# A change to a kernel

A Trainium2 kernel in Tile for eight cores. Each change is traced through the code before it is run; then its result is given, and at the end why.

## The inputs

From the reference program:

~~~python
D_MODEL = 1024
BATCH = 1
SEQ = 512
DEPTH = 1
GRID_W = 64
CTX_LEN = 256
MLA_HEADS = 8
QK_NOPE = 64
QK_ROPE = 32
QK_HEAD = QK_NOPE + QK_ROPE
V_HEAD = 64
Q_LORA = 256
KV_LORA = 128
AXIS_DIM = QK_ROPE // 2
ROPE_BASE = 10000.0
Q_BLOCK = 128
MLA_WIDTH = MLA_HEADS * V_HEAD
GMLP_GROUPS = 8
GMLP_GROUP_DIM = 64
GMLP_WIDTH = GMLP_GROUPS * GMLP_GROUP_DIM
CHUNK = 128
D_MIX = MLA_WIDTH + GMLP_WIDTH
KV_COLS = KV_LORA + QK_ROPE
Q_START = KV_COLS
U_START = KV_COLS + Q_LORA
V_START = U_START + GMLP_WIDTH
IN_COLS = V_START + GMLP_WIDTH
D_FF = 2816
N_MOD = 9
EPS = 1e-6
kernel_name = "hymba_mla_gmlp_macaron_dit_layer"
_drawn_inputs = setup_float32
def setup_float32(seed: int = 0) -> dict:
    key = jax.random.key(0)
    ks = jax.random.split(key, 26)
    f32 = jnp.float32
    def dense(k, shape, fan_in, gain=1.0):
        return jax.random.normal(k, shape, f32) * (gain * fan_in ** -0.5)
    def gain_vec(k, shape):
        return 1.0 + 0.02 * jax.random.normal(k, shape, f32)
    L = DEPTH
    return {
        "x": jax.random.normal(ks[0], (BATCH, SEQ, D_MODEL), f32),
        "c": jax.random.normal(ks[1], (BATCH, D_MODEL), f32),
        "ctx": jax.random.normal(ks[2], (BATCH, CTX_LEN, D_MODEL), f32),
        "c_ctx": jax.random.normal(ks[3], (D_MODEL,), f32),
        "w_ada": dense(ks[4], (L, D_MODEL, N_MOD * D_MODEL), D_MODEL, 0.5),
        "b_ada": 0.02 * jax.random.normal(ks[5], (L, N_MOD * D_MODEL), f32),
        "norm1_w": gain_vec(ks[6], (L, D_MODEL)),
        "ffn1_w1": dense(ks[7], (L, D_MODEL, D_FF), D_MODEL),
        "ffn1_w3": dense(ks[8], (L, D_MODEL, D_FF), D_MODEL),
        "ffn1_w2": dense(ks[9], (L, D_FF, D_MODEL), D_FF),
        "norm2_w": gain_vec(ks[10], (L, D_MODEL)),
        "w_in": dense(ks[11], (L, D_MODEL, IN_COLS), D_MODEL),
        "q_a_norm_w": gain_vec(ks[12], (L, Q_LORA)),
        "w_uq": dense(ks[13], (L, Q_LORA, MLA_HEADS * QK_HEAD), Q_LORA),
        "kv_a_norm_w": gain_vec(ks[14], (L, KV_LORA)),
        "w_ukv": dense(ks[15], (L, KV_LORA, MLA_HEADS * (QK_NOPE + V_HEAD)), KV_LORA),
        "q_norm_w": gain_vec(ks[16], (L, QK_HEAD)),
        "k_norm_w": gain_vec(ks[17], (L, QK_HEAD)),
        "v_norm_w": gain_vec(ks[18], (L, GMLP_GROUPS, GMLP_GROUP_DIM)),
        "w_s": dense(ks[19], (L, GMLP_GROUPS, CHUNK, CHUNK), CHUNK),
        "b_s": gain_vec(ks[20], (L, GMLP_GROUPS, CHUNK)),
        "w_out": dense(ks[21], (L, D_MIX, D_MODEL), D_MIX),
        "norm3_w": gain_vec(ks[22], (L, D_MODEL)),
        "ffn2_w1": dense(ks[23], (L, D_MODEL, D_FF), D_MODEL),
        "ffn2_w3": dense(ks[24], (L, D_MODEL, D_FF), D_MODEL),
        "ffn2_w2": dense(ks[25], (L, D_FF, D_MODEL), D_FF),
    }
def setup_float32(seed=0):
    import zlib
    import numpy as np
    out = dict(_drawn_inputs(seed))
    spreads = {}
    factors = {'ctx': 8.0,
     'c_ctx': 2.791,
     'b_ada': 2.837,
     'norm1_w': 8.0,
     'norm2_w': 8.0,
     'q_a_norm_w': 30.691,
     'w_uq': 2.962,
     'kv_a_norm_w': 35.809,
     'q_norm_w': 26.722,
     'k_norm_w': 30.375,
     'v_norm_w': 34.678,
     'b_s': 34.398,
     'norm3_w': 37.916}
    for name, (base, spread) in spreads.items():
        noise = np.random.default_rng([zlib.crc32(name.encode()), seed]).standard_normal(out[name].shape)
        drawn = base * np.exp(spread * noise) if base else spread * noise
        out[name] = __import__('jax').numpy.asarray(drawn.astype(out[name].dtype))
    for name, factor in factors.items():
        out[name] = (out[name] * factor).astype(out[name].dtype)
    return out
def setup_inputs():
    return {k: jnp.asarray(v).astype(jnp.bfloat16) for k, v in setup_float32(0).items()}
~~~

## The kernel

This version passes the check below.

~~~python
import numpy as np
import concourse.bass as bass
from concourse import mybir
BF = mybir.dt.bfloat16
F32 = mybir.dt.float32
FH = mybir.dt.float16
I32 = mybir.dt.int32
ALU = mybir.AluOpType
ACT = mybir.ActivationFunctionType
X = mybir.AxisListType.X
RG = [list(range(8))]
EPS = 1e-6
GSC = 1.0 / 64
RSS = 10.20185195878799
RSR, RSB, RSC = 2.5264356169986852, -1.675414360244762, 2.767891360046134
CORES = ("core_a", "core_b", "hbm")
def input_shard_spec():
    return {
        "ffn1_w1": (None, None, CORES),
        "ffn1_w3": (None, None, CORES),
        "ffn1_w2": (None, CORES, None),
        "ffn2_w1": (None, None, CORES),
        "ffn2_w3": (None, None, CORES),
        "ffn2_w2": (None, CORES, None),
        "w_uq": (None, None, CORES),
        "w_ukv": (None, None, CORES),
        "w_s": (None, CORES, None, None),
        "b_s": (None, CORES, None),
        "v_norm_w": (None, CORES, None),
    }
def rope_tables():
    rows = np.repeat(np.arange(8, dtype=np.float32), 64)
    cols = np.tile(np.arange(64, dtype=np.float32), 8)
    inv = (10000.0 ** (-np.arange(0, 16, 2, dtype=np.float32) / 16)).astype(np.float32)
    ar, ac = rows[:, None] * inv, cols[:, None] * inv
    ang = np.concatenate([ar, ar, ac, ac], axis=-1)
    sign = np.array(([-1.0] * 8 + [1.0] * 8) * 2, dtype=np.float32)
    cs = np.concatenate([np.cos(ang), np.sin(ang) * sign], axis=-1).astype(np.float32)
    return np.ascontiguousarray(cs.reshape(4, 128, 64).transpose(1, 0, 2))
PERM = [8 + i for i in range(8)] + list(range(8)) + [24 + i for i in range(8)] + [16 + i for i in range(8)]
SWAP = ((0, 8), (8, 0), (16, 24), (24, 16))
MT = [(0, 128), (128, 128), (256, 96)]
F = "fine"
def step(g):
    for v in g:
        if v is not F:
            return
def weave(main, *sides):
    for i, _ in enumerate(main):
        for start, g in sides:
            if i >= start:
                step(g)
def drain(*gens):
    live = list(gens)
    while live:
        live = [g for g in live if next(g, "end") != "end"]
def seq(*gens):
    for g in gens:
        yield from g
def pause(n):
    for _ in range(n):
        yield
def kernel(tc, ins, outs):
    nc = tc.nc
    with tc.manual_schedule(), \
            tc.sbuf_pool(name="sb", bufs=1) as sb, \
            tc.tile_pool(name="wk", bufs=2) as wk, \
            tc.tile_pool(name="dr", bufs=1, space=bass.MemoryType.DRAM) as dr, \
            tc.tile_pool(name="ps", bufs=2, space=bass.MemoryType.PSUM) as ps:
        body(tc, nc, ins, outs[0], sb, wk, dr, ps)
def body(tc, nc, ins, out, sb, wk, dr, ps):
    V, S, T, P, Q = nc.vector, nc.scalar, nc.tensor, nc.gpsimd, nc.sync
    def mk(name, shape, dt=BF):
        return sb.tile(shape, dt, name=name)
    def up_ps():
        return ps.tile([128, 2, 256], F32, tag="up", bufs=3, name="up")
    def dn_ps():
        return ps.tile([128, 512], F32, tag="dn", bufs=2, name="dn")
    def ms_ps(shape, dt=F32):
        return ps.tile(shape, dt, tag="ms", bufs=3, name="ms")
    mall1 = mk("mall1", [128, 8, 2, 2], F32)
    mall2 = mk("mall2", [128, 8, 7, 2], F32)
    rc1 = [mk(f"rc1_{c}", [128, 2, 8, 128], FH) for c in range(3)]
    rc2 = [mk(f"rc2_{c}", [128, 2, 8, 128]) for c in range(2)]
    rc3 = [mk(f"rc3_{c}", [128, 8, 128]) for c in range(4)]
    latA = [mk(f"latA{c}", [128, 2 if c == 0 else 4, 8, 32], FH) for c in range(3)]
    h2A = [mk(f"h2A{c}", [128, 8, 8, 32], FH) for c in range(2)]
    h3A = [mk(f"h3A{c}", [128, 8, 8, 32]) for c in range(2)]
    outS = [mk(f"outS{c}", [128, 1024]) for c in range(4)]
    shared = [mall1, mall2, *rc1, *rc2, *rc3, *latA, *h2A, *h3A, *outS]
    ccm = tc.collective(replica_groups=RG, shared_outs=[t[:] for t in shared], sems=len(shared))
    cc = ccm.__enter__()
    slot = {id(t): s for t, s in zip(shared, cc.sems)}
    def send(t, d, s, **kw):
        return cc.remote_dma_broadcast_einops(d, s, remote_sem=slot[id(t)], **kw)
    def arrive(t, n):
        cc.wait_inc(slot[id(t)], n, acquire=[t[:]])
    A2A = dict(rearrange="R (S p) (c e) -> S (c p) R e", sizes=dict(p=16, e=128))
    cvec = mk("cvec", [16, 128])
    nvec = mk("nvec", [24, 128])
    def ldvec(dst, i, n):
        a = ins[n]
        a = a.rearrange("(o d) -> o d", o=1) if len(a.shape) == 1 else a
        Q.dma_start(out=dst[i * 8:(i + 1) * 8, :], in_=a[0].rearrange("(t p) -> t p", p=128))
    ldvec(cvec, 0, "c")
    ldvec(cvec, 1, "c_ctx")
    tiny = mk("tiny", [1, 2], F32)
    V.memset(tiny[:], 0.0)
    def preload(func):
        S.activation(tiny[:, 1:2], tiny[:, 0:1], func)
    preload(ACT.Silu)
    spid = S.partition_id()
    wada = ins["w_ada"][0].rearrange("(k p) f -> p k f", p=128)
    wa1 = mk("wa1", [128, 8, 256])
    wa2 = wk.tile([128, 8, 896], BF, tag="big", bufs=1, name="wa2")
    S.dma_start(out=wa1[:], in_=wada[:, :, 0:2048].rearrange("p k (r f) -> r p k f", r=8)[bass.ds(spid, 1)].rearrange("r p k f -> (r p) k f"))
    bada1 = mk("bada1", [1, 256])
    bada2 = mk("bada2", [1, 896])
    S.dma_start(out=bada1[:], in_=ins["b_ada"][:, 0:2048].rearrange("o (r f) -> r o f", r=8)[bass.ds(spid, 1)].rearrange("r o f -> (r o) f"))
    identf = mk("identf", [128, 128], F32)
    V.memset(identf[:], 1.0)
    P.affine_select(out=identf[:], in_=identf[:], compare_op=ALU.is_equal, fill=0.0, base=0, pattern=[[-1, 128]], channel_multiplier=1)
    xt = [mk(f"xt{c}", [128, 2, 1024]) for c in range(3)]
    xsrc = [ins["ctx"][0], ins["x"][0][0:256], ins["x"][0][256:512]]
    def ldx(c):
        Q.dma_start(out=xt[c][:], in_=xsrc[c].rearrange("(t p) d -> p t d", p=128))
    ldx(0)
    for i, n in enumerate(["norm1_w", "norm2_w", "norm3_w"]):
        ldvec(nvec, i, n)
    w13 = [(mk("w1_1", [128, 8, 352])[:], mk("w3_1", [128, 8, 352])[:], mk("w2_1", [128, 3, 1024])[:])]
    def ldw(q, f, n):
        w = w13[f - 1][n]
        if n < 2:
            q.dma_start(out=w, in_=ins[f"ffn{f}_w{(1, 3)[n]}"][0].rearrange("(k p) f -> p k f", p=128))
        else:
            w2d = ins[f"ffn{f}_w2"][0]
            q.dma_start(out=w[:, 0:2, :], in_=w2d[0:256].rearrange("(k p) d -> p k d", p=128))
            q.dma_start(out=w[0:96, 2, :], in_=w2d[256:352])
    ldw(Q, 1, 0)
    scr = dr.tile([16, 1], F32, name="scr")
    gates = [0]
    def hold(ap):
        i = gates[0]
        gates[0] += 1
        Q.dma_start(out=scr[i:i + 1, :], in_=ap)
    ident = mk("ident", [128, 128])
    V.tensor_copy(ident[:], identf[:])
    identh = mk("identh", [128, 128], FH)
    V.tensor_copy(identh[:], identf[:])
    ones = mk("ones", [128, 64], FH)
    V.memset(ones[:], 1.0)
    hilo = mk("hilo", [1, 2, 2])
    V.memset(hilo[:, :, 0:1], 1.0)
    V.memset(hilo[:, :, 1:2], 0.0)
    scf = mk("scf", [128, 2, 8], F32)
    sc = mk("sc", [128, 8, 2, 2])
    def rsqrt(xs, shape, tag):
        y, z, u, w = (wk.tile(shape, F32, tag=tag + c, name=tag + c) for c in "yzuw")
        V.tensor_scalar(y[:].bitcast(I32), xs.bitcast(I32), -0.5, float(0x5F3759DF - 2**31), ALU.mult, ALU.add)
        yield F
        if len(shape) == 2:
            for i in range(shape[1]):
                V.scalar_tensor_tensor(z[:, i:i + 1], y[:, i:i + 1], y[:, i:i + 1], xs[:, i:i + 1], ALU.mult, ALU.mult)
        else:
            V.tensor_tensor(z[:], y[:], y[:], ALU.mult)
            yield F
            V.tensor_tensor(z[:], z[:], xs, ALU.mult)
        yield F
        V.scalar_tensor_tensor(u[:], z[:], RSB, z[:], ALU.add, ALU.mult)
        V.scalar_tensor_tensor(w[:], z[:], -RSR, y[:], ALU.add, ALU.mult)
        yield F
        V.scalar_tensor_tensor(y[:], u[:], RSC, w[:], ALU.add, ALU.mult)
        yield F
        return y
    pv = ms_ps([128, 40], BF)
    T.transpose(pv[:, 0:16], cvec[:], ident[0:16, 0:16])
    S.activation(scf[:], pv[:, 0:16].rearrange("p (v t) -> p v t", v=2), ACT.Silu)
    scv = sc[:].rearrange("p t v h -> p v t h")
    V.tensor_copy(scv[:, :, :, 0], scf[:])
    V.tensor_tensor(scv[:, :, :, 1], scf[:], scv[:, :, :, 0], ALU.subtract)
    nw = mk("nw", [128, 3, 8], F32)
    mloc1 = mk("mloc1", [128, 2, 2], F32)
    mloc2 = mk("mloc2", [128, 7, 2], F32)
    def ada(n, w, b, dst, mall):
        pm = ms_ps([128, n, 2, 2])
        for i in range(n):
            for k in range(8):
                T.matmul(pm[:, i], w[:, k, i * 128:(i + 1) * 128], sc[:, k], start=(k == 0), stop=False)
            T.matmul(pm[:, i], b[:, i * 128:(i + 1) * 128], hilo[:], start=False, stop=True)
            if i % 3 == 2:
                yield
        V.tensor_reduce(dst[:], pm[:], X, ALU.add)
        arrive(mall, send(mall, mall[:].rearrange("p r m v -> p r (m v)"), dst[:].rearrange("p m v -> p (m v)"), repeat="R p f -> S p R f"))
        yield
    drain(ada(2, wa1, bada1, mloc1, mall1))
    T.transpose(pv[:, 16:40], nvec[:], ident[0:24, 0:24])
    V.tensor_copy(nw[:], pv[:, 16:40].rearrange("p (m t) -> p m t", m=3))
    A1 = mk("A1", [128, 8, 2], F32)
    B1 = mk("B1", [128, 8, 2], F32)
    def mod(mall, i):
        return mall[:].rearrange("p r m v -> p (r m) v")[:, i * 8:(i + 1) * 8, :]
    def fill(n):
        w = up_ps()
        for _ in range(n):
            T.matmul(w[:, 0, :], identh[:], hT[0][:, 0, :], start=True, stop=True)
    held = []
    hT = [mk(f"hT{c}", [128, 8, 256], FH) for c in range(3)]
    xns = {}
    def pre_sq(ch):
        ss = wk.tile([128, 2], F32, tag="pss", name="pss")
        junk = wk.tile([128, 1024], BF, tag="pjunk", bufs=1, name="pjunk")
        S.activation(junk[:], xt[ch][:, 0, :], ACT.Square, accum_out=ss[:, 0:1])
        if ch == 0:
            junk2 = wk.tile([128, 1024], BF, tag="part", bufs=4, name="junk2")
            V.scalar_tensor_tensor(junk2[:], xt[ch][:, 1, :], 1.0, xt[ch][:, 1, :], ALU.mult, ALU.mult, accum_out=ss[:, 1:2])
        else:
            S.activation(junk[:], xt[ch][:, 1, :], ACT.Square, accum_out=ss[:, 1:2])
        return ss
    def pre_xn(ch, ss):
        m = wk.tile([128, 2], F32, tag="pm", name="pm")
        V.tensor_scalar(m[:], ss[:], RSS / 1024, RSS * EPS, ALU.mult, ALU.add)
        r = yield from rsqrt(m[:], [128, 2], "pn")
        xn = xt[ch][:].bitcast(FH)
        for t in range(2):
            V.tensor_scalar(xn[:, t, :], xt[ch][:, t, :], r[:, t:t + 1], None, ALU.mult)
        return xn
    def pre_tr(xn, q):
        pt = ms_ps([128, 4, 256], FH)
        for c in range(4):
            for t in range(2):
                T.transpose(pt[:, c, t * 128:(t + 1) * 128], xn[:, t, (q * 4 + c) * 128:(q * 4 + c + 1) * 128], identh[:])
        return pt
    def pre_mod(ch, pt, q):
        v = 1 if ch == 0 else 0
        for c in range(4):
            cc_ = q * 4 + c
            if q:
                V.tensor_scalar(hT[ch][:, cc_, :], pt[:, c, :], A1[:, cc_, v:v + 1], B1[:, cc_, v:v + 1], ALU.mult, ALU.add)
            else:
                S.activation(hT[ch][:, cc_, :], pt[:, c, :], ACT.Identity, bias=B1[:, cc_, v:v + 1], scale=A1[:, cc_, v:v + 1])
    def pre(ch):
        ss = pre_sq(ch)
        yield from pause(3)
        xn = yield from pre_xn(ch, ss)
        yield from pause(3)
        for q in range(2):
            pt = pre_tr(xn, q)
            pre_mod(ch, pt, q)
            yield
    def part_out(lhs_list, w_list, dt, pt, n, act=True):
        pd = dn_ps()
        for j, (l, w) in enumerate(zip(lhs_list, w_list)):
            T.matmul(pd[:], l, w[:, n * 512:(n + 1) * 512], start=(j == 0), stop=(j == len(lhs_list) - 1))
        if n == 0 or act:
            S.copy(pt[:, n * 512:(n + 1) * 512], pd[:])
        else:
            V.tensor_copy(pt[:, n * 512:(n + 1) * 512], pd[:])
    def ffn(f, rhs, dst):
        w1, w3, w2 = w13[f - 1]
        dt = FH if f == 1 else BF
        gs = []
        for j, (m0, m) in enumerate(MT):
            pu = up_ps()
            for a, w in ((0, w1), (1, w3)):
                for k in range(8):
                    T.matmul(pu[0:m, a, :], w[:, k, m0:m0 + m], rhs(k), start=(k == 0), stop=(k == 7))
                if a == 0:
                    yield
            s = wk.tile([128, 256], F32, tag="silu", bufs=2, name="silu")
            S.activation(s[0:m, :], pu[0:m, 0, :], ACT.Silu)
            g = wk.tile([128, 256], dt, tag=f"g{j}", bufs=2, name=f"g{j}")
            for t in range(2):
                V.scalar_tensor_tensor(g[0:m, t * 128:(t + 1) * 128].rearrange("m (r p) -> m r p", r=8),
                                       pu[0:m, 1, :].rearrange("m (r t p) -> m t r p", t=2, r=8)[:, t], GSC if f == 1 else 1.0,
                                       s[0:m, :].rearrange("m (r t p) -> m t r p", t=2, r=8)[:, t], ALU.mult, ALU.mult)
            gs.append(g)
            held.append(s)
            yield
        inc = 0
        for t in range(2):
            pt = wk.tile([128, 1024], dt, tag="part", bufs=4, name="part")
            for n in range(2):
                part_out([g[0:m, t * 128:(t + 1) * 128] for g, (_, m) in zip(gs, MT)],
                         [w2[0:m, j, :] for j, (_, m) in enumerate(MT)], dt, pt, n)
                if n == 1:
                    buf, ap, last = dst(t)
                    inc += send(buf, ap, pt[:], **A2A)
                    if last:
                        arrive(buf, inc)
                        inc = 0
                yield
    def ffn1(ch):
        return ffn(1, lambda k: hT[ch][:, k, :], lambda t: (rc1[ch], rc1[ch][:, t], t == 1))
    def ffn2(qc):
        return ffn(2, lambda k: h3A[qc][:, :, k, :], lambda t: (rc3[2 * qc + t], rc3[2 * qc + t][:], True))
    ss0 = pre_sq(0)
    ldw(S, 1, 1)
    hold(mloc1[0:1, 0, 0:1])
    spq = Q.partition_id()
    ldx(1)
    ldw(Q, 1, 2)
    Q.dma_start(out=wa2[:], in_=wada[:, :, 2048:9216].rearrange("p k (r f) -> r p k f", r=8)[bass.ds(spq, 1)].rearrange("r p k f -> (r p) k f"))
    Q.dma_start(out=bada2[:], in_=ins["b_ada"][:, 2048:9216].rearrange("o (r f) -> r o f", r=8)[bass.ds(spq, 1)].rearrange("r o f -> (r o) f"))
    ldx(2)
    xres = mk("xres", [128, 6, 128])
    for j in range(6):
        v = (ins["ctx"][0] if j < 2 else ins["x"][0]).rearrange("(h r t p) (c e) -> h t r c p e", r=8, p=16, t=2, e=128)
        v = v[0 if j < 2 else j // 2 - 1, j % 2]
        Q.dma_start(out=xres[:, j, :], in_=v[bass.ds(spq, 1)].rearrange("r c p e -> (r c) p e"))
    bmt = nc.inline_tensor(np.kron(np.ones((8, 8), np.float32), np.eye(16, dtype=np.float32)), name="bmt")
    Bm = mk("Bm", [128, 128], F32)
    Q.dma_start(out=Bm[:], in_=bmt[:])
    xn0 = xt[0][:].bitcast(FH)
    drain(pre_xn(0, ss0))
    pts = [pre_tr(xn0, q) for q in range(2)]
    V.scalar_tensor_tensor(A1[:], mod(mall1, 1), 1.0, nw[:, 0, :].unsqueeze(2).to_broadcast([128, 8, 2]), ALU.add, ALU.mult)
    V.tensor_copy(B1[:], mod(mall1, 0))
    for q in range(2):
        pre_mod(0, pts[q], q)
    pr1, ada2 = pre(1), ada(7, wa2, bada2, mloc2, mall2)
    weave(ffn1(0), (0, pr1), (7, ada2))
    drain(pr1)
    hold(held[2][0:1, 0:1])
    win = ins["w_in"][0].rearrange("(k p) f -> p k f", p=128)
    wlat = mk("wlat", [128, 8, 416])
    Q.dma_start(out=wlat[:], in_=win[:, :, 0:416])
    wukv = mk("wukv", [128, 128])
    Q.dma_start(out=wukv[:], in_=ins["w_ukv"][0])
    wuq = mk("wuq", [128, 2, 96])
    Q.dma_start(out=wuq[:], in_=ins["w_uq"][0].rearrange("(k p) f -> p k f", p=128))
    nrm = mk("nrm", [128, 3])
    Q.dma_start(out=nrm[:, 0:1], in_=ins["kv_a_norm_w"].rearrange("o p -> p o"))
    Q.dma_start(out=nrm[:, 1:3], in_=ins["q_a_norm_w"].rearrange("o (k p) -> p (o k)", p=128))
    qkn = mk("qkn", [96, 2])
    Q.dma_start(out=qkn[:, 0:1], in_=ins["q_norm_w"].rearrange("o p -> p o"))
    Q.dma_start(out=qkn[:, 1:2], in_=ins["k_norm_w"].rearrange("o p -> p o"))
    qkw = mk("qkw", [128, 2, 32])
    Q.dma_start(out=qkw[:, 0, :], in_=ins["q_norm_w"][0:1, 64:96].to_broadcast([128, 32]))
    Q.dma_start(out=qkw[:, 1, :], in_=ins["k_norm_w"][0:1, 64:96].to_broadcast([128, 32]))
    ipn = np.zeros((32, 64), np.float32)
    ipn[np.arange(32), np.arange(32)] = 1
    ipn[np.array(PERM), 32 + np.arange(32)] = 1
    ipt = nc.inline_tensor(ipn, name="ipt")
    ipf = mk("ipf", [32, 64], F32)
    Q.dma_start(out=ipf[:], in_=ipt[:])
    cst = nc.inline_tensor(rope_tables(), name="ropetab")
    cs = mk("cs", [128, 4, 64], F32)
    Q.dma_start(out=cs[:], in_=cst[:])
    wuv = mk("wuv", [128, 8, 2, 64])
    win_uv = win[:, :, 416:1440].rearrange("p k (a r e) -> r p k a e", a=2, e=64)
    for a in range(2):
        Q.dma_start(out=wuv[:, :, a, :], in_=win_uv[bass.ds(spq, 1), :, :, a, :].rearrange("r p k e -> (r p) k e"))
    wv = mk("wv", [128, 64])
    Q.dma_start(out=wv[:], in_=ins["v_norm_w"][0].to_broadcast([128, 64]))
    bs = mk("bs", [128, 1])
    Q.dma_start(out=bs[:], in_=ins["b_s"][0].rearrange("o p -> p o"))
    wsn = mk("wsn", [128, 128])
    Q.dma_start(out=wsn[:], in_=ins["w_s"][0, 0])
    wo = mk("wo", [128, 1024])
    wod = ins["w_out"][0].rearrange("(a r e) d -> r a e d", a=2, e=64)
    for a in range(2):
        Q.dma_start(out=wo[a * 64:(a + 1) * 64, :], in_=wod[bass.ds(spq, 1), a].rearrange("r e d -> (r e) d"))
    MN = ["G1c", "A2c", "B2c", "G1x", "A2x", "B2x", "G5", "A3", "B3", "G8"]
    MG = mk("MG", [128, 12, 128], F32)
    CM = mk("CM", [128, 12, 8], F32)
    def mods2():
        for i, (kind, m, v, a) in enumerate([("g", 0, 1, 0.5 / GSC), ("a", 2, 1, 1), ("b", 1, 1, 1.0), ("g", 0, 0, 0.5 / GSC), ("a", 2, 0, 1), ("b", 1, 0, 1.0),
                                             ("g", 3, 0, 1.0), ("a", 5, 0, 2), ("b", 4, 0, 1.0), ("g", 6, 0, 0.5)]):
            src = mod(mall2, m)[:, :, v]
            if kind == "a":
                P.tensor_scalar(CM[:, i, :], src, 1.0, None, ALU.add)
                P.tensor_tensor(CM[:, i, :], CM[:, i, :], nw[:, a, :], ALU.mult)
            else:
                P.tensor_scalar(CM[:, i, :], src, a, None, ALU.mult)
        yield
        for b, n in enumerate((4, 4, 2)):
            rep = wk.tile([128, 4, 8, 16], F32, tag="part", bufs=4, name="rep")
            P.tensor_copy(rep[:, 0:n].rearrange("e i c p -> e (i c) p"), CM[:, 4 * b:4 * b + n, :].rearrange("e i c -> e (i c)").unsqueeze(2).to_broadcast([128, 8 * n, 16]))
            yield
            pg = ms_ps([128, 4, 128])
            for i in range(n):
                T.matmul(pg[:, i, :], rep[:, i].rearrange("e c p -> e (c p)"), identf[:], start=True, stop=True)
            S.copy(MG[:, 4 * b:4 * b + n, :], pg[:, 0:n, :])
        yield
    def M(n):
        return MG[:, MN.index(n), :]
    def bc2(n):
        return M(n).unsqueeze(1).to_broadcast([128, 2, 128])
    lats = [mk(f"lat{c}", [128, 2 if c == 0 else 4, 32], FH) for c in range(3)]
    x1 = [mk(f"x1_{c}", [128, 2, 128], F32) for c in range(3)]
    x2 = [mk(f"x2_{c}", [128, 2, 128], F32) for c in range(2)]
    h2 = [mk(f"h2_{c}", [128, 8, 32], FH) for c in range(3)]
    h3 = [mk(f"h3_{c}", [128, 8, 32]) for c in range(2)]
    def reduce8(recv, idt):
        pr = ms_ps([128, 2, 128])
        for r in range(8):
            T.matmul(pr[:], idt[:], recv[:, :, r, :], start=(r == 0), stop=(r == 7))
        return pr
    def norm_T(x, A, B, dst, dt, idt, fills=False):
        ss = wk.tile([128, 2], F32, tag="ss", name="ss")
        junk = wk.tile([128, 128], BF, tag="junk", name="junk")
        for t in range(2):
            S.activation(junk[:], x[:, t, :], ACT.Square, accum_out=ss[:, t:t + 1])
        xa = wk.tile([128, 2, 128], F32, tag="xa", name="xa")
        V.tensor_tensor(xa[:], x, bc2(A), ALU.mult)
        yield from pause(2)
        if fills:
            fill(8)
        pst = ms_ps([128, 2])
        T.matmul(pst[:], Bm[:], ss[:], start=True, stop=True)
        if fills:
            fill(9)
        m = wk.tile([128, 2], F32, tag="m", name="m")
        V.tensor_scalar(m[:], pst[:], RSS / 1024, RSS * EPS, ALU.mult, ALU.add)
        yield F
        r = yield from rsqrt(m[:], [128, 2], "rn")
        hn = wk.tile([128, 2, 128], dt, tag="hn", name="hn")
        for t in range(2):
            V.scalar_tensor_tensor(hn[:, t, :], xa[:, t, :], r[:, t:t + 1], M(B), ALU.mult, ALU.add)
        yield from pause(2)
        pt = ms_ps([128, 2, 8, 16], dt)
        for t in range(2):
            T.transpose(pt[:, t].rearrange("e c p -> e (c p)"), hn[:, t, :], idt[:])
        if fills:
            fill(3)
        S.copy(dst.rearrange("e c (t p) -> e t c p", t=2), pt[:])
        yield
    def owner1(ch):
        v = "c" if ch == 0 else "x"
        pr = reduce8(rc1[ch], identh)
        V.tensor_tensor(x1[ch][:], pr[:], bc2("G1" + v), ALU.mult)
        yield F
        V.tensor_tensor(x1[ch][:], x1[ch][:], xres[:, 2 * ch:2 * ch + 2, :], ALU.add)
        yield F
        yield from norm_T(x1[ch][:], "A2" + v, "B2" + v, h2[ch][:], FH, identh, fills=ch == 2)
        ms = [(0, 128)] + ([] if ch == 0 else [(160, 128), (288, 128)]) + [(128, 32)]
        pl = ms_ps([128, 4, 32])
        for i, (o, m) in enumerate(ms):
            for k in range(8):
                T.matmul(pl[0:m, i, :], wlat[:, k, o:o + m], h2[ch][:, k, :], start=(k == 0), stop=(k == 7))
        n = len(ms)
        V.tensor_copy(lats[ch][:, 0:n - 1, :], pl[:, 0:n - 1, :])
        V.tensor_copy(lats[ch][0:32, n - 1, :], pl[0:32, n - 1, :])
        arrive(latA[ch], send(latA[ch], latA[ch][:], lats[ch][:], repeat="R e m p -> S e m R p"))
        if ch:
            arrive(h2A[ch - 1], send(h2A[ch - 1], h2A[ch - 1][:], h2[ch][:], repeat="R e c p -> S e c R p"))
        yield
    for l in lats:
        P.memset(l[:], 0.0)
    ow0 = seq(ada2, pause(2), mods2(), owner1(0))
    pr2 = pre(2)
    weave(ffn1(1), (0, ow0), (0, pr2))
    drain(pr2)
    ip = mk("ip", [32, 64], FH)
    nrmf = mk("nrmf", [128, 3], F32)
    wukvn = mk("wukvn", [128, 128], FH)
    wuqn = mk("wuqn", [128, 2, 128], FH)
    qk96 = mk("qk96", [96, 2], F32)
    TQ = mk("TQ", [128, 4, 64], F32)
    TK = mk("TK", [128, 4, 64], F32)
    wvf = mk("wvf", [128, 64], F32)
    bsf = mk("bsf", [128, 1], F32)
    wsT = mk("wsT", [128, 128])
    kT = mk("kT", [97, 768], FH)
    qT = mk("qT", [97, 512], FH)
    vaug = mk("vaug", [128, 6, 65])
    mixT = mk("mixT", [128, 512])
    negm = mk("negm", [128, 4, 97])
    sgp = mk("sgp", [128, 4, 128])
    def small():
        P.memset(kT[96:97, :], 1.0)
        P.memset(vaug[:], 1.0)
        P.memset(negm[:], 0.0)
        P.tensor_copy(ip[:], ipf[:])
        P.tensor_copy(nrmf[:], nrm[:])
        P.tensor_scalar(wukvn[:], wukv[:], nrmf[:, 0:1], None, ALU.mult)
        P.memset(qk96[:], 1.0)
        P.tensor_copy(qk96[0:64, :], qkn[0:64, :])
        P.tensor_scalar(qk96[:, 0:1], qk96[:, 0:1], float(96 ** -0.5), None, ALU.mult)
        yield
        for k in range(2):
            P.tensor_scalar(wuqn[:, k, 0:96], wuq[:, k, :], nrmf[:, k + 1:k + 2], None, ALU.mult)
        for (d, s) in SWAP:
            P.tensor_copy(wuqn[:, :, 96 + d:104 + d], wuqn[:, :, 64 + s:72 + s])
        for i, tb in ((1, TK), (0, TQ)):
            wp = mk(f"wp{i}", [128, 64], F32)
            P.tensor_copy(wp[:, 0:32], qkw[:, i, :])
            for (d, s) in SWAP:
                P.tensor_copy(wp[:, 32 + d:40 + d], qkw[:, i, s:s + 8])
            P.tensor_tensor(tb[:], cs[:], wp[:].unsqueeze(1).to_broadcast([128, 4, 64]), ALU.mult)
        yield
        P.tensor_copy(wvf[:], wv[:])
        P.tensor_copy(bsf[:], bs[:])
        pw = ms_ps([128, 128], BF)
        T.transpose(pw[:], wsn[:], ident[:])
        S.copy(wsT[:], pw[:])
        yield
    def head(ch):
        q = ch > 0
        nm = 4 if q else 2
        la = latA[ch][:].rearrange("e m r p -> e m (r p)")
        sq = wk.tile([128, 3, 256], BF, tag="sqL", name="sqL")
        S.activation(sq[:, 0:nm - 1, :], la[:, 0:nm - 1, :], ACT.Square)
        pk = ms_ps([128, 512])
        kv = pk[:, 0:256].rearrange("p (t f) -> p t f", t=2)
        pe = pk[:, 256:384].rearrange("p (t f) -> p t f", t=2)
        st = pk[:, 384:388].rearrange("p (j t) -> p j t", t=2)
        if q:
            pq = ms_ps([128, 512])
            qq = pq[:, 0:256].rearrange("p (t f) -> p t f", t=2)
        for t in range(2):
            sl = slice(t * 128, t * 128 + 128)
            T.matmul(kv[:, t, :], la[:, 0, sl], wukvn[:], start=True, stop=True)
            T.matmul(pe[:, t, :], la[0:32, nm - 1, sl], ip[:], start=True, stop=True)
            if q:
                for k in range(2):
                    T.matmul(qq[:, t, :], la[:, 1 + k, sl], wuqn[:, k, :], start=(k == 0), stop=(k == 1))
        for t in range(2):
            sl = slice(t * 128, t * 128 + 128)
            T.matmul(st[:, 0, t:t + 1], sq[:, 0, sl], ones[:, 0:1], start=True, stop=True)
            if q:
                for k in range(2):
                    T.matmul(st[:, 1, t:t + 1], sq[:, 1 + k, sl], ones[:, 0:1], start=(k == 0), stop=(k == 1))
        s2 = wk.tile([128, 2, 192], F32, tag="s2", name="s2")
        S.activation(s2[:, :, 0:64], kv[:, :, 0:64], ACT.Square)
        S.activation(s2[:, :, 64:96], pe[:, :, 0:32], ACT.Square)
        if q:
            S.activation(s2[:, :, 96:192], qq[:, :, 0:96], ACT.Square)
        kt = wk.tile([128, 2, 96], FH, tag="kt", name="kt")
        t1 = wk.tile([128, 2, 64], F32, tag="t1", name="t1")
        if q:
            V.tensor_tensor(t1[:], pe, TK[:, 2 * (ch - 1):2 * ch, :], ALU.mult)
            qt = wk.tile([128, 2, 96], FH, tag="qt", name="qt")
            t2 = wk.tile([128, 2, 64], F32, tag="t2", name="t2")
            V.tensor_tensor(t2[:], qq[:, :, 64:128], TQ[:, 2 * (ch - 1):2 * ch, :], ALU.mult)
            V.tensor_tensor(t1[:, :, 0:32], t1[:, :, 0:32], t1[:, :, 32:64], ALU.add)
            V.tensor_tensor(t2[:, :, 0:32], t2[:, :, 0:32], t2[:, :, 32:64], ALU.add)
        else:
            V.tensor_tensor(t1[:, :, 0:32], pe[:, :, 0:32], qkw[:, 1, :].unsqueeze(1).to_broadcast([128, 2, 32]), ALU.mult)
        yield F
        n = 4 if q else 3
        sm = wk.tile([128, 3, 2], F32, tag="sm", name="sm")
        XX = wk.tile([128, 4, 2], F32, tag="XX", name="XX")
        e = wk.tile([128, 6, 2], F32, tag="XE", name="XE")
        V.tensor_scalar(XX[:, 2, :], st[:, 0, :], RSS / 128, RSS * EPS, ALU.mult, ALU.add)
        V.tensor_scalar(e[:, 0, :], st[:, 0, :], RSS / 128 / 96, RSS * EPS / 96, ALU.mult, ALU.add)
        V.tensor_reduce(sm[:, 0, :], s2[:, :, 0:64], X, ALU.add)
        V.reciprocal(e[:, 1, :], e[:, 0, :])
        V.tensor_reduce(sm[:, 1, :], s2[:, :, 64:96], X, ALU.add)
        if q:
            V.tensor_scalar(e[:, 3, :], st[:, 1, :], RSS * EPS / 256, RSS * EPS * EPS, ALU.mult, ALU.add)
            V.tensor_reduce(sm[:, 2, :], s2[:, :, 96:192], X, ALU.add)
        V.scalar_tensor_tensor(e[:, 2, :], sm[:, 1, :], 96 * EPS, e[:, 0, :], ALU.add, ALU.mult)
        V.tensor_tensor(e[:, 4, :], sm[:, 0, :], e[:, 1, :], ALU.mult)
        V.tensor_scalar(e[:, 5, :], sm[:, 1, :], RSS / 96, RSS * EPS, ALU.mult, ALU.add)
        yield F
        V.scalar_tensor_tensor(XX[:, 0, :], sm[:, 0, :], RSS / 96, e[:, 2, :], ALU.mult, ALU.add)
        V.scalar_tensor_tensor(XX[:, 1, :], e[:, 4, :], (RSS / 96) ** 2, e[:, 5, :], ALU.mult, ALU.add)
        if q:
            V.scalar_tensor_tensor(XX[:, 3, :], sm[:, 2, :], RSS / 96, e[:, 3, :], ALU.mult, ALU.add)
        yield
        Y = yield from rsqrt(XX[:, 0:n, :], [128, n, 2], f"rh{n}")
        def sc2(i, w):
            return Y[:, i, :].unsqueeze(2).to_broadcast([128, 2, w])
        V.tensor_tensor(kt[:, :, 0:64], kv[:, :, 0:64], sc2(0, 64), ALU.mult)
        yield F
        V.tensor_tensor(kt[:, :, 64:96], t1[:, :, 0:32], sc2(1, 32), ALU.mult)
        yield F
        if q:
            V.tensor_tensor(qt[:, :, 0:64], qq[:, :, 0:64], sc2(3, 64), ALU.mult)
            yield F
            V.tensor_tensor(qt[:, :, 64:96], t2[:, :, 0:32], sc2(3, 32), ALU.mult)
        yield from pause(2)
        pT = ms_ps([96, 2, 128], FH)
        for t in range(2):
            T.transpose(pT[:, t, :], kt[:, t, :], identh[:])
        S.activation(kT[0:96, ch * 256:(ch + 1) * 256], pT[:].rearrange("p t f -> p (t f)"), ACT.Copy, scale=qk96[:, 1:2])
        if q:
            pT2 = ms_ps([96, 2, 128], FH)
            for t in range(2):
                T.transpose(pT2[:, t, :], qt[:, t, :], identh[:])
            V.tensor_scalar(qT[0:96, (ch - 1) * 256:ch * 256], pT2[:].rearrange("p t f -> p (t f)"), qk96[:, 0:1], None, ALU.mult)
        V.tensor_tensor(vaug[:, 2 * ch:2 * ch + 2, 0:64], kv[:, :, 64:128], sc2(2, 64), ALU.mult)
        yield
    def gmlp(qc):
        ha = h2A[qc][:].rearrange("e c r p -> e c (r p)")
        pu = dn_ps()
        uv = pu[:, 0:256].rearrange("p (t f) -> p t f", t=2)
        for t in range(2):
            for k in range(8):
                T.matmul(uv[:, t, :], ha[:, k, t * 128:t * 128 + 128], wuv[:, k, :, :].rearrange("p a e -> p (a e)"), start=(k == 0), stop=(k == 7))
        ge = wk.tile([128, 2, 128], F32, tag="ge", name="ge")
        S.activation(ge[:], uv, ACT.Gelu_apprx_tanh)
        s2 = wk.tile([128, 2, 64], F32, tag="gs2", name="gs2")
        S.activation(s2[:], ge[:, :, 64:128], ACT.Square)
        yield
        sm = wk.tile([128, 2], F32, tag="gsm", name="gsm")
        V.tensor_reduce(sm[:], s2[:], X, ALU.add)
        yield F
        V.tensor_scalar(sm[:], sm[:], RSS / 64, RSS * EPS, ALU.mult, ALU.add)
        yield F
        r = yield from rsqrt(sm[:], [128, 2], "rg")
        vn = wk.tile([128, 2, 64], BF, tag="vn", name="vn")
        for t in range(2):
            V.scalar_tensor_tensor(vn[:, t, :], ge[:, t, 64:128], r[:, t:t + 1], wvf[:], ALU.mult, ALU.mult)
        yield
        sp = pu[:, 256:384].rearrange("p (t f) -> p t f", t=2)
        for t in range(2):
            T.matmul(sp[:, t, :], wsT[:], vn[:, t, :], start=True, stop=True)
        for t in range(2):
            V.scalar_tensor_tensor(sgp[:, 2 * qc + t, 64:128], sp[:, t, :], bsf[:], ge[:, t, 0:64], ALU.add, ALU.mult)
        yield
    def ffn2_loads():
        big = wk.tile([128, 8704], BF, tag="big", bufs=1, name="big2")
        w13.append((big[:, 0:2816].rearrange("p (k f) -> p k f", k=8), big[:, 2816:5632].rearrange("p (k f) -> p k f", k=8),
                    big[:, 5632:8704].rearrange("p (k f) -> p k f", k=3)))
        for n in range(3):
            ldw(Q, 2, n)
            yield
    hold(x1[0][0:1, 0, 0:1])
    sm0, ow1 = seq(ow0, small(), pause(1), head(0)), owner1(1)
    weave(ffn1(2), (0, sm0), (3, ow1))
    drain(sm0, ow1)
    hold(x1[1][0:1, 0, 0:1])
    drain(ffn2_loads())
    preload(ACT.Gelu_apprx_tanh)
    h1g, g0g = head(1), gmlp(0)
    step(h1g)
    drain(owner1(2), h1g)
    mxs = wk.tile([128, 4, 2], F32, tag="mxs", bufs=1, name="mxs")
    def scores_old(qc, t):
        i = 2 * qc + t
        p1 = dn_ps()
        T.matmul(p1[:], qT[0:96, i * 128:(i + 1) * 128], kT[0:96, 0:512], start=True, stop=True)
        V.tensor_reduce(mxs[:, i, 0:1], p1[:], X, ALU.max)
    def scores_new(qc):
        p2 = up_ps()
        for t in range(2):
            i = 2 * qc + t
            T.matmul(p2[:, t, :], qT[0:96, i * 128:(i + 1) * 128], kT[0:96, 512:768], start=True, stop=True)
        V.tensor_reduce(mxs[:, 2 * qc:2 * qc + 2, 1], p2[:], X, ALU.max)
        V.tensor_reduce(negm[:, 2 * qc:2 * qc + 2, 96:97], mxs[:, 2 * qc:2 * qc + 2, :], X, ALU.max, negate=True)
    def put_max(qc):
        pm = ms_ps([97, 2, 128])
        for t in range(2):
            T.matmul(pm[:, t, :], negm[:, 2 * qc + t, :], ident[:], start=True, stop=True)
        S.copy(qT[96:97, qc * 256:(qc + 1) * 256], pm[96:97].rearrange("p t f -> p (t f)"))
    pTs = [wk.tile([128, 6, 256], BF, tag="pT", name="pT") for _ in range(2)]
    def expo(qc):
        qs = slice(qc * 256, (qc + 1) * 256)
        for j in range(3):
            pp = up_ps()
            for a in range(2):
                k = 2 * j + a
                T.matmul(pp[:, a, :], kT[:, k * 128:(k + 1) * 128], qT[:, qs], start=True, stop=True)
            S.activation(pTs[qc][:, 2 * j:2 * j + 2, :], pp[:], ACT.Exp)
    def values(qc):
        qs = slice(qc * 256, (qc + 1) * 256)
        po = ms_ps([128, 2, 65])
        for t in range(2):
            for k in range(6):
                T.matmul(po[:, t, :], pTs[qc][:, k, t * 128:(t + 1) * 128], vaug[:, k, :], start=(k == 0), stop=(k == 5))
        rs = wk.tile([128, 2], F32, tag="rs", name="rs")
        V.reciprocal(rs[:], po[:, :, 64])
        for t in range(2):
            V.tensor_scalar(sgp[:, 2 * qc + t, 0:64], po[:, t, 0:64], rs[:, t:t + 1], None, ALU.mult)
        fill(4)
        pm = ms_ps([128, 2, 128], BF)
        for t in range(2):
            T.transpose(pm[:, t, :], sgp[:, 2 * qc + t, :], ident[:])
        V.tensor_copy(mixT[:, qs].rearrange("m (t r p) -> m r t p", t=2, r=8), pm[:].rearrange("m a (r t p) -> m (a r) t p", r=4, t=2))
        fill(2)
    def project(qc):
        inc = 0
        for t in range(2):
            pt = wk.tile([128, 1024], BF, tag="part", bufs=4, name="part")
            for n in range(2):
                part_out([mixT[:, (2 * qc + t) * 128:(2 * qc + t + 1) * 128]], [wo[:]], BF, pt, n, act=False)
            inc += send(rc2[qc], rc2[qc][:, t], pt[:], **A2A)
        arrive(rc2[qc], inc)
    def owner2(qc):
        pr = reduce8(rc2[qc], ident)
        V.tensor_tensor(x2[qc][:], pr[:], bc2("G5"), ALU.mult)
        yield F
        V.tensor_tensor(x2[qc][:], x2[qc][:], x1[qc + 1][:], ALU.add)
        yield from norm_T(x2[qc][:], "A3", "B3", h3[qc][:], BF, ident, fills=qc == 0)
        arrive(h3A[qc], send(h3A[qc], h3A[qc][:].rearrange("e r c p -> e r (c p)"), h3[qc][:].rearrange("e c p -> e (c p)"), repeat="R p f -> S p R f"))
        yield
    for t in range(2):
        scores_old(0, t)
    drain(g0g)
    h2g, g1g = head(2), gmlp(1)
    next(h2g)
    next(g1g)
    preload(ACT.Exp)
    fill(8)
    drain(h2g)
    scores_new(0)
    scores_old(1, 0)
    put_max(0)
    scores_old(1, 1)
    scores_new(1)
    expo(0)
    put_max(1)
    expo(1)
    values(0)
    drain(g1g)
    project(0)
    values(1)
    project(1)
    preload(ACT.Silu)
    def owner3(i):
        qc, t = i // 2, i % 2
        pr = ms_ps([128, 128])
        for r in range(8):
            T.matmul(pr[:], ident[:], rc3[i][:, r, :], start=(r == 0), stop=(r == 7))
        o = wk.tile([128, 128], F32, tag="o", name="o")
        V.tensor_tensor(o[:], pr[:], M("G8"), ALU.mult)
        ob = wk.tile([128, 128], BF, tag="ob", name="ob")
        V.tensor_tensor(ob[:], o[:], x2[qc][:, t, :], ALU.add)
        arrive(outS[i], send(outS[i], outS[i][:].rearrange("q (c e) -> q c e", c=8), ob[:], repeat="R (c p) e -> S (R p) c e", sizes=dict(p=16, e=128)))
        ov = out[0].rearrange("(h r t p) d -> h t r p d", r=8, t=2, p=16)[qc, t]
        Q.dma_start(out=ov, in_=outS[i][:])
        yield
    drain(owner2(0), owner2(1))
    drain(ffn2(0))
    ow3 = seq(owner3(0), owner3(1))
    weave(ffn2(1), (4, ow3))
    drain(ow3)
    drain(owner3(2))
    drain(owner3(3))
    ccm.__exit__(None, None, None)
~~~

## The check

Each version is built for the chip and then run in the instruction-level simulator with its race detector on. The run must end, and the outputs must be finite and agree with the reference within bounds. A version can fail by a data race, a semaphore race, a deadlock, NaN or inf, wrong values, a read of memory that it has not written, or a refusal by the build. The simulator fills memory that was never written with NaN and refuses most reads of bytes that still belong to an earlier tile. Tile gives a tile its slot at its first write; tiles of one tag take their slots in the order in which the code first writes them, while other ready work may be reordered; a deadlock over slots is found when the kernel is built. The race detector takes semaphore waits and drains, with what follows from them, as order. Queue order serves between TensorE's matmuls and transposes, except in the row-tile case below; on another engine it does not order a compute instruction's write after an earlier compute instruction's read, whatever the distance. It also counts as data races, when nothing orders them, two engines on one PSUM bank and 32-partition quadrant, reads included; two matmuls from different row tiles of one tiling mode into one bank and quadrant; and two Pool instructions in which different Q7 cores both read or both write the same 16 partitions, the cores being counted from each operand's start partition. A wait on an engine's compute instruction covers its earlier compute instructions. Most reads of SBUF or PSUM bytes last written under another tensor's name are refused, padding included.

## Change 1, to the kernel above

~~~diff
--- before.py
+++ after.py
@@ -360,6 +360,13 @@
     wod = ins["w_out"][0].rearrange("(a r e) d -> r a e d", a=2, e=64)
     for a in range(2):
         Q.dma_start(out=wo[a * 64:(a + 1) * 64, :], in_=wod[bass.ds(spq, 1), a].rearrange("r e d -> (r e) d"))
+    def ffn2_loads():
+        hold(CM[0:1, 0, 0:1])
+        big = wk.tile([128, 8704], BF, tag="big", bufs=1, name="big2")
+        w13.append((big[:, 0:2816].rearrange("p (k f) -> p k f", k=8), big[:, 2816:5632].rearrange("p (k f) -> p k f", k=8),
+                    big[:, 5632:8704].rearrange("p (k f) -> p k f", k=3)))
+        for n in range(3):
+            ldw(Q, 2, n)
     MN = ["G1c", "A2c", "B2c", "G1x", "A2x", "B2x", "G5", "A3", "B3", "G8"]
     MG = mk("MG", [128, 12, 128], F32)
     CM = mk("CM", [128, 12, 8], F32)
@@ -372,6 +379,7 @@
                 P.tensor_tensor(CM[:, i, :], CM[:, i, :], nw[:, a, :], ALU.mult)
             else:
                 P.tensor_scalar(CM[:, i, :], src, a, None, ALU.mult)
+        ffn2_loads()
         yield
         for b, n in enumerate((4, 4, 2)):
             rep = wk.tile([128, 4, 8, 16], F32, tag="part", bufs=4, name="rep")
@@ -442,6 +450,8 @@
         V.tensor_copy(lats[ch][:, 0:n - 1, :], pl[:, 0:n - 1, :])
         V.tensor_copy(lats[ch][0:32, n - 1, :], pl[0:32, n - 1, :])
         arrive(latA[ch], send(latA[ch], latA[ch][:], lats[ch][:], repeat="R e m p -> S e m R p"))
+        if ch == 1:
+            yield
         if ch:
             arrive(h2A[ch - 1], send(h2A[ch - 1], h2A[ch - 1][:], h2[ch][:], repeat="R e c p -> S e c R p"))
         yield
@@ -610,23 +620,15 @@
         for t in range(2):
             V.scalar_tensor_tensor(sgp[:, 2 * qc + t, 64:128], sp[:, t, :], bsf[:], ge[:, t, 0:64], ALU.add, ALU.mult)
         yield
-    def ffn2_loads():
-        big = wk.tile([128, 8704], BF, tag="big", bufs=1, name="big2")
-        w13.append((big[:, 0:2816].rearrange("p (k f) -> p k f", k=8), big[:, 2816:5632].rearrange("p (k f) -> p k f", k=8),
-                    big[:, 5632:8704].rearrange("p (k f) -> p k f", k=3)))
-        for n in range(3):
-            ldw(Q, 2, n)
-            yield
-    hold(x1[0][0:1, 0, 0:1])
-    sm0, ow1 = seq(ow0, small(), pause(1), head(0)), owner1(1)
+    sm0, ow1 = seq(ow0, small()), owner1(1)
     weave(ffn1(2), (0, sm0), (3, ow1))
-    drain(sm0, ow1)
-    hold(x1[1][0:1, 0, 0:1])
-    drain(ffn2_loads())
+    drain(sm0)
+    drain(ow1)
+    drain(head(0))
+    h1g, g0g, g1g, o2g = head(1), gmlp(0), gmlp(1), owner1(2)
+    step(h1g)
     preload(ACT.Gelu_apprx_tanh)
-    h1g, g0g = head(1), gmlp(0)
-    step(h1g)
-    drain(owner1(2), h1g)
+    drain(o2g, h1g)
     mxs = wk.tile([128, 4, 2], F32, tag="mxs", bufs=1, name="mxs")
     def scores_old(qc, t):
         i = 2 * qc + t
@@ -644,18 +646,20 @@
         pm = ms_ps([97, 2, 128])
         for t in range(2):
             T.matmul(pm[:, t, :], negm[:, 2 * qc + t, :], ident[:], start=True, stop=True)
-        S.copy(qT[96:97, qc * 256:(qc + 1) * 256], pm[96:97].rearrange("p t f -> p (t f)"))
+        dst, src = qT[96:97, qc * 256:(qc + 1) * 256], pm[96:97].rearrange("p t f -> p (t f)")
+        if qc == 0:
+            S.copy(dst, src)
+        else:
+            V.tensor_copy(dst, src)
     pTs = [wk.tile([128, 6, 256], BF, tag="pT", name="pT") for _ in range(2)]
-    def expo(qc):
+    def expo(qc, j):
         qs = slice(qc * 256, (qc + 1) * 256)
-        for j in range(3):
-            pp = up_ps()
-            for a in range(2):
-                k = 2 * j + a
-                T.matmul(pp[:, a, :], kT[:, k * 128:(k + 1) * 128], qT[:, qs], start=True, stop=True)
-            S.activation(pTs[qc][:, 2 * j:2 * j + 2, :], pp[:], ACT.Exp)
+        pp = up_ps()
+        for a in range(2):
+            k = 2 * j + a
+            T.matmul(pp[:, a, :], kT[:, k * 128:(k + 1) * 128], qT[:, qs], start=True, stop=True)
+        S.activation(pTs[qc][:, 2 * j:2 * j + 2, :], pp[:], ACT.Exp)
     def values(qc):
-        qs = slice(qc * 256, (qc + 1) * 256)
         po = ms_ps([128, 2, 65])
         for t in range(2):
             for k in range(6):
@@ -664,7 +668,8 @@
         V.reciprocal(rs[:], po[:, :, 64])
         for t in range(2):
             V.tensor_scalar(sgp[:, 2 * qc + t, 0:64], po[:, t, 0:64], rs[:, t:t + 1], None, ALU.mult)
-        fill(4)
+    def finish(qc):
+        qs = slice(qc * 256, (qc + 1) * 256)
         pm = ms_ps([128, 2, 128], BF)
         for t in range(2):
             T.transpose(pm[:, t, :], sgp[:, 2 * qc + t, :], ident[:])
@@ -688,25 +693,32 @@
         yield
     for t in range(2):
         scores_old(0, t)
-    drain(g0g)
-    h2g, g1g = head(2), gmlp(1)
+    h2g = head(2)
+    next(g0g)
+    fill(6)
     next(h2g)
     next(g1g)
     preload(ACT.Exp)
-    fill(8)
-    drain(h2g)
+    fill(4)
+    drain(h2g, g0g)
     scores_new(0)
     scores_old(1, 0)
     put_max(0)
+    expo(0, 0)
+    scores_new(1)
     scores_old(1, 1)
-    scores_new(1)
-    expo(0)
+    expo(0, 1)
+    expo(0, 2)
     put_max(1)
-    expo(1)
+    expo(1, 0)
+    drain(g1g)
     values(0)
-    drain(g1g)
+    expo(1, 1)
+    expo(1, 2)
+    finish(0)
     project(0)
     values(1)
+    finish(1)
     project(1)
     preload(ACT.Silu)
     def owner3(i):
~~~

### Trace

1. The hunks, in the order of the diff.
   - `ffn2_loads` moves up to before `MN`. It gains `hold(CM[0:1, 0, 0:1])` (row of `scr`, queue Q) and loses its yields. It touches tag `big` (bufs=1) and `w13`.
   - `mods2` calls it after the ten CM entries.
   - `owner1` yields between the `latA` send and the `h2A` send when `ch == 1`.
   - The old `ffn2_loads`, two `hold` calls on `x1` and the `pause(1), head(0)` tail of `sm0` go. `sm0`, `ow1` and `head(0)` are drained in turn, and the four generators are made together.
   - `put_max` picks ScalarE for `qc == 0` and VectorE for `qc == 1`, writing `qT[96:97]`.
   - `expo` takes `j`, with one `up` tile per call.
   - `values` is split, its tail becoming `finish`; `fill(4)` goes.
   - The attention sequence is reordered: `g0g`, `g1g`, `h2g`, `scores_new`, `scores_old`, `expo`, `values`. It touches `mxs`, `negm`, tags `dn`, `up`, `ms`.

2. Does `big2` take the slot of `wa2` while `wa2` is still needed? `ada2` is first in `ow0 = seq(ada2, pause(2), mods2(), owner1(0))`, so its last matmul reading `wa2` is written before `mods2` starts. In the first weave `ada2` steps at i = 7, 8, 9: it yields after tiles 2 and 5, then after the send, and is done. The release of `wa2` depends on those TensorE reads, and the first DMA into `big2` comes behind it. `hold(CM...)` waits for Pool's write of CM, which follows `arrive(mall2, ...)`; nothing that feeds `mall2` sits behind this hold on Q. The row index is 2 of 16, since the earlier holds used 0 and 1. This closes without a cycle.

3. Does `w13[1]` exist before `ffn2`? The append runs in the second weave, on `mods2`'s first step (step 3 of `ow0`, after two pauses). `ffn2(0)` is drained at the end. `ldw(Q, 2, n)` runs after the append. Rows 96 to 127 of the third `w2` block are not loaded, and `part_out` uses `w2[0:m, j, :]` with m = 96 there, so they are not read.

4. Do the removed `hold` calls carry a needed order? They made Q wait on `x1[0]` and `x1[1]` before the weight loads. Those loads write only `big2`, whose slot release supplies the order found in step 2. Nothing else depended on them.

5. Is `h2A[0]` still sent before it is read, given the extra yield? `drain(ow1)` runs the generator to its end, past the second send, before `head(0)` and long before `next(g0g)` reads `h2A[0]`. `latA[1]` is sent earlier still, so `head(1)` finds it. `h2[1]` is not rewritten in between.

6. PSUM slots for `ms` (3). `step(h1g)` runs to the plain yield after `XX`, leaving `pk` and `pq` held. `drain(o2g, h1g)` then interleaves `owner1(2)`, whose tiles each end in an evacuation before the next. `pT` and `pT2` of the head are each emptied by their copy before another allocation needs that slot. The order matches the previous `step(h1g)` followed by the drain. `head(0)` is drained alone beforehand, so its `pk` is free.

7. Slots for `dn` (2). `scores_old(0, 0)` and `(0, 1)` take two and end in their reductions. `next(g0g)` takes one and holds it until `sp` is consumed; `next(g1g)` holds the other. `drain(h2g, g0g)` finishes `g0g`, freeing one. `scores_old(1, 0)` and `scores_old(1, 1)` pass through that one in turn while `g1g` keeps its own until `drain(g1g)`. `project(0)` follows that drain. No cycle appears.

8. `put_max(1)` uses `V.tensor_copy` from `pm[96:97]` to `qT[96:97]`. VectorE may read PSUM, the output is fp16 in SBUF, and source and destination both start at partition 96. Legal, and Tile adds the wait on TensorE.

9. Who writes `mxs`, and when? It is `mxs = wk.tile([128, 4, 2], F32, tag="mxs", bufs=1, name="mxs")` with no memset. `scores_old(qc, t)` writes `mxs[:, i, 0:1]` with i = 2·qc + t. `scores_new(qc)` writes `mxs[:, 2*qc:2*qc+2, 1]` and then, in the same call, reads both columns: `V.tensor_reduce(negm[:, 2 * qc:2 * qc + 2, 96:97], mxs[:, 2 * qc:2 * qc + 2, :], X, ALU.max, negate=True)`.
   - `scores_old(0, 0)`, `(0, 1)`: entries [0, 0] and [1, 0] written.
   - `scores_new(0)`: writes [0, 1] and [1, 1], reads rows 0 and 1. All four exist.
   - `scores_old(1, 0)`: writes [2, 0].
   - `put_max(0)`, `expo(0, 0)`.
   - `scores_new(1)`: writes [2, 1] and [3, 1], reads rows 2 and 3, namely [2, 0], [2, 1], [3, 0], [3, 1].
   - `scores_old(1, 1)`: writes [3, 0], only now.

10. Can entry [3, 0] reach the reduce in another way? The old order ran `scores_old(1, 1)` before `scores_new(1)`; the diff leaves `scores_old(1, 1)` where it was and puts `scores_new(1)` above it. Tile takes dependencies from the order of the code, so the later write becomes a write after read and is made to wait for the reduce rather than feed it. The tag `mxs` has a single tile, so no earlier tile of that name supplied those bytes. The reduce therefore reads 128 partitions of one fp32 word that nobody wrote under that name. On every schedule this happens.

11. What would follow: `negm[:, 3, 96]` could take on arbitrary content, `put_max(1)` would move it into `qT[96, 384:512]`, and `expo(1, j)` would carry it into the softmax. The unwritten read precedes all of that.

12. The remaining places. `expo(0, 0)` reads `qT[96, 0:256]` after `put_max(0)`. `values(0)` comes after `expo(0, 2)`. `finish(0)` transposes `sgp` rows 0 and 1, whose upper halves come from the drained `g0g`; `finish(1)` follows `drain(g1g)`. `mixT` is written before `project` in both cases. `up` tiles are consumed one per call. None of these fails.

13. Weighing: the slots, semaphores and early loads close, and no build refusal shows on the printed lines. The single fault is the reordered pair in step 9, which is certain and is met at the VectorE reduce inside `scores_new(1)`. The forecast is a read of memory never written, ahead of any NaN in the output.

Verdict before the run: it reads memory that it has not written, or goes out of bounds (chance of passing: 3 in 100).

### Result

The version read memory that it had not written, or went out of bounds.

~~~text
concourse.bass_interp.WorkerFailure: Worker process crashed during simulation: 1 (exit code 1), 2 (exit code 1), 3 (exit code 1), 4 (exit code 1), 5 (exit code 1), 6 (exit code 1), 7 (exit code 1), 8 (exit code 1)
Worker 1 raised RuntimeError: Attempt to read data for sbuf tensor mxs_1196 (id: 205) accessed memory that's partially uninitialized
(The other workers' errors are in this exception's `raised`, and on stderr.)
~~~

## Trying a fix

Step 9 of the trace found this fault. The message's `mxs_1196` is the single `mxs` tile, and its "partially uninitialized" bytes are entry [3, 0], which `scores_new(1)` reduces before `scores_old(1, 1)` writes it. The repair restores that order alone and keeps `expo(0, 0)` ahead of both.

~~~diff
--- before.py
+++ after.py
@@ -706,6 +706,6 @@
     put_max(0)
     expo(0, 0)
+    scores_old(1, 1)
     scores_new(1)
-    scores_old(1, 1)
     expo(0, 1)
     expo(0, 2)
~~~

All eight entries of `mxs` are then written before the reduce that reads them, so `negm` and `qT[96:97]` hold real maxima. `scores_old(1, 1)` passes through the `dn` slot that `scores_old(1, 0)` frees while `g1g` holds the other, and `scores_new(1)` takes one of three `up` slots. The remaining risk is a fault that the early stop hid: the early `big2` loads, the ScalarE and VectorE split in `put_max`, or the interleaved generators. None shows in the code. Chance of passing: 90 in 100.

The patched version passed the check.

The run confirms that all entries of `mxs` are now written before they are read, and that no further fault of change 1 stops the check; the patched version was not run on a chip. The patch cures the fault. It gives up the place of `scores_new(1)` directly after `expo(0, 0)` and keeps the rest of the new order. The code shows no second place to mend, and no run tested the other hunks alone.

## Why change 1 failed

The rule that decides the case is that a read by a VectorE reduce must find its bytes already written under the tile's own name. It comes from the check, and the order of the calls comes from the code. Tile takes its dependencies from that order, so a write placed after the reduce can only be made to follow it. Before the change both `scores_old` calls of the second query chunk stood above `scores_new(1)`. On a chip the reduce would take whatever those SBUF bytes held as a maximum over the first 512 keys.

The trace in hindsight. The forecast was right, by the real cause, with steps 9 and 10 as the deciding steps.

To carry over. When calls are reordered around a read of a tile that several calls fill part by part, list in code order the writer of each part that is read and check that each precedes the read.
